# A change to a kernel

A Trainium2 kernel in Tile. Each change is traced through the code before it is run; then its result is given, and at the end why.

## The inputs

From the reference program:

~~~python
D_MODEL = 1024
BATCH = 1
SEQ = 256
DEPTH = 2
N_MIXERS = 2
N_POOL_LAYERS = (DEPTH + 1) // 2
N_MOBA_LAYERS = DEPTH // 2
POOL_WINDOWS = (2, 4, 8, 16)
N_POOL_GROUPS = len(POOL_WINDOWS)
POOL_GROUP = D_MODEL // N_POOL_GROUPS
HEAD_DIM = 64
N_HEADS = D_MODEL // HEAD_DIM
MOBA_BLOCK = 256
MOBA_TOPK = 3
Q_CHUNK = 128
NUM_BUCKETS = 32
MAX_DISTANCE = 1024
D_FF = 4 * D_MODEL
EPS = 1e-6
DEPTH_2 = 1
N_META = 16
GDN_HEADS = D_MODEL // 256
GDN_DK = 128
GDN_DV = 128
FOX_HEADS = D_MODEL // 128
FOX_DH = 64
D_MIX = GDN_HEADS * GDN_DV + FOX_HEADS * FOX_DH
CONV_K = 4
CHUNK = 64
BLOCK_Q = 128
D_FF_2 = -(-8 * D_MODEL // (3 * 256)) * 256
MASK_VALUE = -1e30
GDN_QKV = 2 * GDN_HEADS * GDN_DK + GDN_HEADS * GDN_DV
IN_SIZES = (GDN_HEADS * GDN_DK, GDN_HEADS * GDN_DK, GDN_HEADS * GDN_DV, GDN_HEADS * GDN_DV,
            GDN_HEADS, GDN_HEADS,
            FOX_HEADS * FOX_DH, FOX_HEADS * FOX_DH, FOX_HEADS * FOX_DH, FOX_HEADS)
D_IN = sum(IN_SIZES)
def setup_inputs(seed=0):
    out = dict(first_inputs(seed))
    for name, value in second_inputs(seed + 1).items():
        if name != "x":
            out[name + "_2"] = value
    return out
def setup_inputs(seed=0):
    import zlib
    import numpy as np
    out = dict(_drawn_inputs(seed))
    spreads = {}
    factors = {'norm_mix': 6.763,
     'norm_mlp': 3.533,
     'pool_scale': 3.283,
     'attn_norm_w_2': 3.532,
     'gdn_norm_w_2': 22.208,
     'ffn_norm_w_2': 12.621,
     'final_norm_w_2': 23.117,
     'fgate_b_2': 2.99}
    for name, (base, spread) in spreads.items():
        noise = np.random.default_rng([zlib.crc32(name.encode()), seed]).standard_normal(out[name].shape)
        drawn = base * np.exp(spread * noise) if base else spread * noise
        out[name] = __import__('jax').numpy.asarray(drawn.astype(out[name].dtype))
    for name, factor in factors.items():
        out[name] = (out[name] * factor).astype(out[name].dtype)
    return out
~~~

## The kernel

This version passes the check below. Parts that the changes do not touch are left out, as marked.

~~~python
import numpy as np
import concourse.bacc as bacc
import concourse.bass as bass
import concourse.tile as tile
from concourse import mybir
from concourse.bass_utils import run_bass_kernel_spmd
F32 = mybir.dt.float32
F32R = mybir.dt.float32r
I32 = mybir.dt.int32
AF = mybir.ActivationFunctionType
ALU = mybir.AluOpType
AX = mybir.AxisListType
P = 128
D = 1024
KT = D // P
S = 256
NMETA = 16
T2 = NMETA + S
DFF = 4096
DFF2 = 2816
EPS = 1e-6
NEG = -1e30
POOL_WINDOWS = (2, 4, 8, 16)
PADW = 16
NH = 16
GH = 4
FH = 8
PIECE = 1024
RSQRT_MAGIC = 1597463007.0
T5_STARTS = [0, 1, 2, 3, 4, 5, 6, 7, 8, 9, 10, 11, 12, 13, 14, 15, 16, 21, 27, 35, 46, 59, 77, 99, 128, 166, 216]
B_BAND = 0
B_EDGE = 4 * 128
B_PREV = B_EDGE + 4 * PADW
B_N = B_PREV + 4 * PADW
# ... lines 35 to 40 stand in the diff
M_TRIU = M_FMASK + T2
M_GT = M_TRIU + 128
M_N = M_GT + 128
def shape_constants():
    bd = np.zeros((P, B_N), np.float32)
    mk = np.zeros((P, M_N), np.float32)
    i = np.arange(P)
    mk[:, M_TRIU:M_TRIU + P] = i[:, None] <= i[None, :]
    mk[:, M_GT:M_GT + P] = i[:, None] > i[None, :]
    for n in range(7):
        m = 1 << n
        same = (i[:, None] // (2 * m)) == (i[None, :] // (2 * m))
# ... lines 53 to 69 left out
    return np.eye(P, dtype=np.float32), bd, mk, onehot
V_NMIX0, V_NMLP0, V_NMIX1, V_NMLP1, V_ATT, V_FFN, V_C = 0, 1, 2, 3, 4, 5, 6
# ... lines 72 to 89 left out
def interleave(main, filler, ratio=None):
    owed = 0.0
    for r in main:
        owed += r if ratio is None else ratio
# ... lines 94 to 98 left out
def build(tc, a, out, dbg=None):
    nc = tc.nc
    vec, act, pe, pool, sp = nc.vector, nc.scalar, nc.tensor, nc.gpsimd, nc.sync
    from contextlib import ExitStack
    ctx = ExitStack()
    with ctx:
# ... lines 105 to 108 left out
        work = ctx.enter_context(tc.tile_pool(name="work", bufs=2))
# ... lines 110 to 121 left out
        def raw_piece(src, name):
            cols = src.shape[1]
            r = wraw.tile([P, 2048], F32, tag="raw", name=name)
            sp.dma_start(r[:, :cols], src)
            return r
        fences = []
        def set_fences():
            traced = nc.cur_bb.bb.instructions
            fences[:] = [next(i for i in reversed(traced) if i.engine == e)
                         for e in (mybir.EngineType.DVE, mybir.EngineType.Activation)]
        def later():
            st = ExitStack()
            for f in fences:
                st.enter_context(tc.issue_after(f))
            return st
        class Chunk:
            def __init__(self, src, name, raw=None, spare=0, inmraw=0):
                self.src, self.name, self.spare, self.inmraw = src, name, spare, inmraw
                self.pieces = {}
                self.raw = {}
                if raw is not None:
                    sp.dma_start(raw[2], src)
                    self.raw[0] = raw[2]
            def piece(self, i):
                if i not in self.pieces:
                    self.piece_hi(i)
                    self.piece_lo(i)
                return self.pieces[i]
            def piece_hi(self, i):
                c0 = i // 2 * 2048
                if c0 not in self.raw:
                    n = min(2048, self.src.shape[1] - c0)
                    self.raw[c0] = raw_piece(self.src[:, c0:c0 + n], f"{self.name}_r{c0}")
                r = self.raw[c0][:, i % 2 * PIECE:(i % 2 + 1) * PIECE]
                if i < self.spare or i < self.inmraw:
                    if i < self.inmraw:
                        both = p1.tile([P, 2048], F32R, tag="mraw", name=f"{self.name}_m{i}", bufs=2)
                    else:
                        both = big_tile(f"{self.name}_p{i}", F32R)
                    hi, lo = both[:, :PIECE], both[:, PIECE:2 * PIECE]
                else:
                    hi = wsp.tile([P, PIECE], F32R, tag="whi", name=f"{self.name}_h{i}")
                    lo = wsp.tile([P, PIECE], F32R, tag="wlo", name=f"{self.name}_l{i}")
                self.pieces[i] = (hi, lo)
                with later():
                    act.activation(hi, r, AF.Copy)
            def piece_lo(self, i):
                hi, lo = self.pieces[i]
                r = self.raw[i // 2 * 2048][:, i % 2 * PIECE:(i % 2 + 1) * PIECE]
                with later():
                    vec.tensor_tensor(lo, r, hi.bitcast(F32), ALU.subtract)
# ... lines 173 to 176 left out
        def split_chunk(src, name, spare=0):
            return Chunk(src, name, spare=spare)
        def mm3(ps, l, r, first, last):
            pe.matmul(ps, l[0], r[0], start=first, stop=False)
            pe.matmul(ps, l[0], r[1], start=False, stop=False)
            pe.matmul(ps, l[1], r[0], start=False, stop=last)
        x = const.tile([P, 2, D], F32, name="x")
        vecs = const.tile([P, 15 * KT], F32, name="vecs")
# ... lines 185 to 192 left out
        def vcol(v):
            return vecs[:, v * KT:(v + 1) * KT]
        def rsqrt_col(v, n, name, rows=P):
            y = work.tile([P, n], F32, tag=f"rs_y{n}", name=f"{name}_y", bufs=4)
            h = work.tile([P, n], F32, tag=f"rs_h{n}", name=f"{name}_h", bufs=2)
            t = work.tile([P, n], F32, tag=f"rs_t{n}", name=f"{name}_t", bufs=2)
            y, h, t = y[:rows], h[:rows], t[:rows]
            vec.tensor_scalar(y.bitcast(I32), v.bitcast(I32), -0.5, RSQRT_MAGIC, ALU.mult, ALU.add)
            vec.tensor_scalar(h, v, -0.5, None, ALU.mult)
            for _ in range(3):
                if n == 1:
                    vec.scalar_tensor_tensor(t, y, y, h, ALU.mult, ALU.mult)
                else:
                    vec.tensor_tensor(t, y, y, ALU.mult)
                    vec.tensor_tensor(t, t, h, ALU.mult)
                vec.scalar_tensor_tensor(y, t, 1.5, y, ALU.add, ALU.mult)
            return y
        def square_sum(src, ss, n, name, rows=P):
            sq = work.tile([P, 512], F32, tag="sq", name=f"{name}_sq{n}", bufs=1)
            act.activation(sq[:rows], src, AF.Square, accum_out=ss[:rows, n:n + 1])
        def ss_tile(name):
            return work.tile([P, 2], F32, tag="ss", name=f"{name}_ss", bufs=4)
        def row_rstd(ss, name, rows=P):
            v = work.tile([P, 1], F32, tag="ssv", name=f"{name}_v", bufs=4)
            vec.tensor_scalar(v[:rows], ss[:rows, 0:1], ss[:rows, 1:2], D * EPS, ALU.add, ALU.add)
            return rsqrt_col(v[:rows], 1, name, rows)
        def normed(xs, ss, name, rows=P):
            y = row_rstd(ss, name, rows)
            xn = big_tile(f"{name}_xn")[:rows, :D]
# ... lines 222 to 225 left out
        def sums_of(xs, name, rows=P):
            ss = ss_tile(name)
            for n in range(2):
                square_sum(xs[:, n * 512:(n + 1) * 512], ss, n, name, rows)
            return ss
# ... lines 231 to 237 left out
        def pair_scaled(tp, scale, shift, kt, name, rows=P):
            hf = work.tile([P, T2], F32, tag="prob", name=f"{name}_hf{kt}", bufs=4)
            hf = hf[:, :2 * P].rearrange("p (k n) -> p k n", k=2)[:, :, :rows]
            for k in range(2):
                o, src = hf[:, k], tp[:, (kt + k) % 4 * P:(kt + k) % 4 * P + rows]
                col = slice(kt + k, kt + k + 1)
                if shift is None:
                    act.activation(o, src, AF.Copy, scale=scale[:, col])
                else:
                    act.activation(o, src, AF.Identity, bias=shift[:, col], scale=scale[:, col])
            return hf
        def pair_split(hf, hi, lo, c0, kt, rows=P):
# ... lines 250 to 256 left out
        def hl_tiles(name, n):
            hi = big_tile(f"{name}_hi", F32R)[:, :KT * n].rearrange("p (k n) -> p k n", k=KT)
            lo = big_tile(f"{name}_lo", F32R)[:, :KT * n].rearrange("p (k n) -> p k n", k=KT)
# ... lines 260 to 262 left out
        p1 = p1ctx.enter_context(tc.tile_pool(name="p1", bufs=1))
        def t2k(name, bufs=8):
            return p1.tile([P, 512], F32, tag="t2k", name=name, bufs=bufs)
        cact = const.tile([P, KT], F32, name="cact")
        act.activation(cact, vcol(V_C), AF.Silu)
        modcol = [const.tile([P, 4 * KT], F32, name=f"modcol{i}") for i in range(2)]
        gates = {}
        COL_OF = {0: 0, 1: 1, 3: 2, 4: 3}
        def gate_tile(i, j):
            if (i, j) not in gates:
                gates[i, j] = p1.tile([P, D], F32, tag="gate", name=f"gate{i}{j}", bufs=2)
            return gates[i, j]
        def col_bias(i, s, hf, tp):
            j = COL_OF[s] * KT + hf * 4
            b0 = (V_B + i * 4 + COL_OF[s]) * KT + hf * 4
            dst = modcol[i][:, j:j + 4]
            vec.tensor_tensor(dst, tp[:, :4], vecs[:, b0:b0 + 4], ALU.add)
            if s in (1, 4):
                nv = (V_NMIX0, V_NMLP0, V_NMIX1, V_NMLP1)[2 * i + (s == 4)] * KT + hf * 4
                vec.scalar_tensor_tensor(dst, dst, 1.0, vecs[:, nv:nv + 4], ALU.add, ALU.mult)
        def mod_units(i, s):
            units = []
            for hf in range(2):
                st = {}
                def unit(q, hf=hf, st=st):
                    r = p1.tile([P, 2048], F32, tag="mraw", name=f"wm{i}{s}{hf}{q}", bufs=2)
                    sp.dma_start(r, a["w_mod"][i, s, hf, q])
                    if q == 0:
                        st["ac"] = t2k(f"macc{i}{s}{hf}")
                    ac = st["ac"]
                    for k in range(4):
                        kt = 4 * q + k
                        w = r[:, k * 512:(k + 1) * 512]
                        if kt == 0:
                            vec.tensor_scalar(ac, w, cact[:, kt:kt + 1], None, ALU.mult)
                        else:
                            vec.scalar_tensor_tensor(ac, w, cact[:, kt:kt + 1], ac, ALU.mult, ALU.add)
# ... lines 300 to 302 left out
                    if s in COL_OF:
                        for k in range(4):
                            pe.matmul(tp[:, k:k + 1], ac[:, k * P:(k + 1) * P], ones[:, 0:1], start=True, stop=True)
                        col_bias(i, s, hf, tp)
                    else:
                        pe.matmul(tp, ones, ac, start=True, stop=True)
# ... lines 309 to 311 left out
                        vec.tensor_tensor(gate_tile(i, j)[:, hf * 512:(hf + 1) * 512], tp, brow, ALU.add)
                units += [lambda u=unit: u(0), lambda u=unit: u(1)]
            return units
        def add_to_x(ps, tok, n, gate, ss, name):
# ... lines 316 to 318 left out
            if gate is None:
                vec.tensor_tensor(xs, ps, xs, ALU.add)
            else:
                tmp = t2k(f"{name}_t")
                vec.tensor_tensor(tmp, ps, gate[:, n * 512:(n + 1) * 512], ALU.mult)
                vec.tensor_tensor(xs, tmp, xs, ALU.add)
            if ss is not None:
                square_sum(xs, ss, n, name)
        VA = {mybir.EngineType.DVE, mybir.EngineType.Activation}
        def boundary(ac, gate, scale, shift, h, c0, name, final=None, ahead=None):
            with tc.manual_schedule(engines=VA | {mybir.EngineType.PE} if ahead else VA):
                ss = [ss_tile(f"{name}{t}") for t in range(2)]
                sq = [ss_tile(f"{name}q{t}") for t in range(2)] if final is not None else ss
                src = [x[:, t] for t in range(2)]
                if final is not None:
                    src = [big_tile(f"{name}_q{t}")[:, :D] for t in range(2)]
                xn = [big_tile(f"{name}_xn{t}")[:, :D] for t in range(2)]
                tps = [None, None]
                ys = {}
                def add(t, n):
                    c = slice(n * 512, (n + 1) * 512)
                    add_to_x(ac[t, n], t, n, gate, None, f"{name}{t}{n}")
                    if final is not None:
                        vec.tensor_tensor(src[t][:, c], x[:, t, c], final[:, c], ALU.mult)
                def squares(t, n):
                    c = slice(n * 512, (n + 1) * 512)
                    square_sum(x[:, t, c], ss[t], n, f"{name}{t}")
# ... lines 346 to 364 stand in the diff
                    for kt in range(KT):
                        pe.transpose(tps[t][kt // 4][:, kt % 4 * P:(kt % 4 + 1) * P], xn[t][:, kt * P:(kt + 1) * P], ident)
                def scaled(t, kt):
                    return pair_scaled(tps[t][kt // 4], scale, shift, kt, f"{name}{t}")
                def split(hf, t, kt):
                    pair_split(hf, *h, c0 + t * P, kt)
# ... lines 371 to 382 stand in the diff
                    products(8)
                    w.piece_lo(2)
                    split(scaled(0, 0), 0, 0)
                    split(scaled(0, 2), 0, 2)
                    hf = scaled(0, 4)
                    hf2 = scaled(0, 6)
                    w.piece_hi(3)
                    add(1, 0)
                    squares(1, 0)
                    split(hf, 0, 4)
                    split(hf2, 0, 6)
                    add(1, 1)
                    squares(1, 1)
                    w.piece_lo(3)
                    normalize(1)
                    for kt in range(0, KT, 2):
                        split(scaled(1, kt), 1, kt)
                    set_fences()
# ... lines 401 to 424 stand in the diff
        inorder.__enter__()
        rows0 = big_tile("rows0")
        pool.memset(rows0[:2, :D], 1.0)
        sp.dma_start(rows0[:1, :2 * D], a["rows0"][:, :2 * D])
        rows1 = big_tile("rows1")
        sp.dma_start(rows1[:1, :2 * D], a["rows0"][:, 2 * D:4 * D])
        rows2 = big_tile("rows2")
        sp.dma_start(rows2[:1, :D], a["rows0"][:, 4 * D:])
        bands = big_tile("bands")[:, :B_N]
        sp.dma_start(bands, a["bands"])
        cbc = t2k("cbc")[:, :2 * P].rearrange("p (k n) -> p k n", k=2)
        halves = [slice(hf * 512, (hf + 1) * 512) for hf in range(2)]
        def first_tiles(where, name):
            if where == "split":
# ... lines 439 to 442 left out
        class FirstHalf:
            def __init__(self, s, hf, where):
                self.s, self.hf = s, hf
                self.ac = t2k(f"macc0{s}{hf}")
                self.ws = []
                for q in range(2):
                    rr = first_tiles(where[q], f"wm0{s}{hf}{q}")
                    src = a["w_mod"][0, s, hf, q]
                    if where[q] == "split":
                        for g in range(2):
                            sp.dma_start(rr[g], src[:, g * PIECE:(g + 1) * PIECE])
                    else:
                        sp.dma_start(rr[2], src)
                    self.ws += [rr[k // 2][:, k % 2 * 512:(k % 2 + 1) * 512] for k in range(4)]
            def products(self, shared=True):
                ac, ws = self.ac, self.ws
                if not shared:
                    vec.tensor_scalar(ac, ws[0], cact[:, 0:1], None, ALU.mult)
                    for kt in range(1, 3):
                        vec.scalar_tensor_tensor(ac, ws[kt], cact[:, kt:kt + 1], ac, ALU.mult, ALU.add)
                    return
                act.activation(ac, ws[0], AF.Copy, scale=cact[:, 0:1])
                for kt in range(1, 3):
                    pr = t2k(f"mpr0{self.s}{self.hf}{kt}")
                    act.activation(pr, ws[kt], AF.Copy, scale=cact[:, kt:kt + 1])
                    pool.tensor_tensor(ac, ac, pr, ALU.add)
            def sums(self):
                for kt in range(3, KT - 2):
                    vec.scalar_tensor_tensor(self.ac, self.ws[kt], cact[:, kt:kt + 1], self.ac, ALU.mult, ALU.add)
            def rows(self, tp):
                n, src = {0: (1, rows1[:, :D]), 1: (2, rows0[:, :D]), 2: (1, rows1[:, D:2 * D])}[self.s]
                pe.matmul(tp, ones[:n], src[:n, halves[self.hf]], start=True, stop=False)
                for kt in range(KT - 2, KT):
                    pe.matmul(tp, cbc[:, kt - KT + 2], self.ws[kt], start=False, stop=False)
                pe.matmul(tp, ones, self.ac, start=False, stop=True)
            def cols(self, tp):
                for k in range(4):
                    c = slice(k * P, (k + 1) * P)
                    for kt in range(KT - 2, KT):
                        pe.matmul(tp[:, k:k + 1], self.ws[kt][:, c], cact[:, kt:kt + 1], start=kt == KT - 2, stop=False)
                    pe.matmul(tp[:, k:k + 1], self.ac[:, c], ones[:, 0:1], start=False, stop=True)
        def pair_rstd(ss, name):
            v = work.tile([P, 2], F32, tag="ssv2", name=f"{name}_v", bufs=2)
            for t in range(2):
                vec.tensor_scalar(v[:, t:t + 1], ss[t][:, 0:1], ss[t][:, 1:2], D * EPS, ALU.add, ALU.add)
            y = rsqrt_col(v, 2, name)
# ... lines 489 to 491 left out
        for hf in range(2):
            nwp.append(mm_tile(f"nw{hf}"))
            pe.matmul(nwp[hf], ones[:1], rows0[:1, D + hf * 512:D + (hf + 1) * 512], start=True, stop=True)
        ss = [sums_of(x[:, t], f"n0{t}") for t in range(2)]
        for k in range(2):
            act.activation(cbc[:, k], ones, AF.Copy, scale=cact[:, KT - 2 + k:KT - 1 + k])
        y = pair_rstd(ss, "n0")
        h0 = [big_tile(f"h0{t}")[:, :D] for t in range(2)]
        for hf, c in enumerate(halves):
# ... lines 501 to 503 left out
        def apply():
            s, c, tp = late.pop(0)
            for t in range(2):
                vec.tensor_tensor(h0[t][:, c], h0[t][:, c], tp, ALU.mult if s else ALU.add)
        def one(s, hf, where):
            half = FirstHalf(s, hf, where)
            half.products()
# ... lines 511 to 545 left out
        one(0, 0, ("raw", "split"))
        apply()
        wp = Chunk(a["w_pool"], "wpool", first_tiles("mraw", "wpool"))
        one(1, 1, ("split", "split"))
        apply()
        wp.piece(0)
        one(0, 1, ("split", "split"))
# ... lines 553 to 556 left out
        for hf, c in enumerate(halves):
# ... lines 558 to 563 left out
        g1[0].products()
# ... lines 565 to 569 left out
        g1[1].products()
# ... lines 571 to 573 left out
        sc2 = FirstHalf(4, 0, ("split", "split"))
        sh2 = FirstHalf(3, 0, ("split", "split"))
        sc2.products()
        ss = [ss_tile(f"pool{t}") for t in range(2)]
        for hf, c in enumerate(halves):
            if hf:
# ... lines 580 to 582 left out
                sh2.products()
            vec.tensor_tensor(gate_tile(0, 0)[:, c], gate_tile(0, 0)[:, c], g1p[hf], ALU.mult)
            for t in range(2):
                add_to_x(accs[t, hf], t, hf, gates[0, 0], ss[t], f"pool{t}{hf}")
# ... lines 587 to 589 left out
        y = pair_rstd(ss, "mlp0n")
        sc2b = FirstHalf(4, 1, ("split", "mraw"))
        sh2b = FirstHalf(3, 1, ("mraw", "raw"))
        wu0 = Chunk(a["w_up_0"][0], "wu00")
        sc2b.products()
        xn0 = []
        for t in range(2):
            xn = big_tile(f"mlp0_xn{t}")[:, :D]
# ... lines 598 to 600 left out
            for kt in range(KT):
# ... lines 602 to 607 left out
        sh2b.products(False)
# ... lines 609 to 612 left out
        mod0 = (modcol[0][:, 3 * KT:4 * KT], modcol[0][:, 2 * KT:3 * KT])
# ... lines 614 to 622 left out
        set_fences()
        pending = mod_units(0, 5) + [u for s in (1, 0, 2, 4, 3, 5) for u in mod_units(1, s)]
        def ride(left):
            if len(pending) > left:
                with later():
# ... lines 628 to 630 left out
        def ws_steps(w, h, ft, ps, c0=0, n=S):
            for kt in range(KT):
                mm3(ps, w(ft * PIECE + kt * P, P), hl(h, kt, slice(c0, c0 + n)), kt == 0, kt == KT - 1)
                if kt % 4 == 3:
                    yield
        def weights_stationary(w, h, ft, ps, c0=0, n=S):
            for _ in ws_steps(w, h, ft, ps, c0, n):
                pass
        def tm_steps(w, h, tok0, m, ps):
            for kt in range(KT):
                mm3(ps, hl(h, kt, slice(tok0, tok0 + m)), w(kt * 512, 512), kt == 0, kt == KT - 1)
                if kt % 2:
                    yield
        def token_major(w, h, tok0, m, ps):
            for _ in tm_steps(w, h, tok0, m, ps):
                pass
# ... lines 647 to 653 stand in the diff
                c = k * D + n * 512
                mm3(ac[t, n], aT(j, k, t), w(c, 512), j == 0 and k == 0, j == nchunk - 1 and k == kk - 1)
            for j in range(nchunk):
                w, kk = chunk(j)
                if j < nchunk - 1:
                    for k in range(kk):
                        for t in range(2):
                            for n in range(2):
                                one(j, w, k, t, n, kk)
                            yield j
                else:
                    for k in range(kk):
# ... lines 666 to 676 stand in the diff
                try:
                    next(gen)
                except StopIteration as e:
                    return e.value
        def prefetch(w, n=4):
            def go():
                for i in range(n):
                    w.piece(i)
            return go
        def mlp(i, h, w0, wn, at):
            def act2(src, name):
                r = t2k(f"{name}r")
                act.activation(r, src, AF.Relu)
                sq = t2k(f"{name}q")
                act.activation(sq, r, AF.Square)
                return sq
            def a_tile(j):
                return big_tile(f"a{i}{j}", F32R)[:, :2048].rearrange("p (h k n) -> p h k n", h=2, k=4)
            def up_first():
                w = w0
                ab = a_tile(0)
                for t in range(2):
                    ps = mm_tile(f"up{i}0{t}")
                    token_major(w, h, t * P, P, ps)
                    sq = act2(ps, f"up{i}0{t}")
                    tp = tp_tile(f"upt{i}{t}")
                    for k in range(4):
                        pe.transpose(tp[:, k * P:(k + 1) * P], sq[:, k * P:(k + 1) * P], ident)
# ... lines 705 to 708 left out
            def up(j):
                w = w0 if j == 0 else split_chunk(a[f"w_up_{i}"][j - i], f"wu{i}{j}")
                ab = a_tile(j)
                for pr in range(2):
# ... lines 713 to 717 left out
                    sq = act2(ps, f"up{i}{j}{pr}")
                    ks = slice(2 * pr, 2 * pr + 2)
                    h_ap = ab[:, 0, ks].rearrange("p k n -> p (k n)")
                    l_ap = ab[:, 1, ks].rearrange("p k n -> p (k n)")
                    vec.tensor_copy(h_ap, sq)
                    vec.tensor_tensor(l_ap, sq, h_ap.bitcast(F32), ALU.subtract)
                return ab
            acts = {0: up_first() if i else up(0)}
            def chunk(j):
                at(j)
                if j < 7:
                    acts[j + 1] = up(j + 1)
# ... lines 730 to 736 stand in the diff
            nm = work.tile([P, 1], F32, tag="pnmax", name=f"{name}_nm", bufs=4)
            sm = work.tile([P, 1], F32, tag="psum", name=f"{name}_s", bufs=4)
            rs = work.tile([P, 1], F32, tag="prs", name=f"{name}_rs", bufs=4)
            vec.tensor_tensor_reduce(out=p, in0=ps, in1=bias, scale=1.0, scalar=-3e38, op0=ALU.add, op1=ALU.max,
                                     accum_out=m)
            vec.tensor_scalar(nm, m, -1.0, None, ALU.mult)
            act.activation(p, p, AF.Exp, bias=nm, accum_out=sm)
            vec.reciprocal(rs, sm)
            vec.tensor_scalar(p, p, rs, None, ALU.mult)
            return p
        toep = dram.tile([NH, 384], F32, name="toep")
# ... lines 748 to 758 left out
        def attention(i, h, w0, wn):
            vt = big_tile("att_v")[:, :2 * D].rearrange("p (t d) -> p t d", t=2)
            qT = big_tile("att_q")[:, :KT * S].rearrange("p (k n) -> p k n", k=KT)
            kT = big_tile("att_k")[:, :KT * S].rearrange("p (k n) -> p k n", k=KT)
            ohl = hl_tiles("att_o", S)
            toep_ap = toep[:, :]
            def values(n):
                w = split_chunk(a["w_v"][n], f"wv{n}") if n else w0
                for t in range(2):
                    ps = mm_tile(f"v{n}{t}")
                    yield from tm_steps(w, h, t * P, P, ps)
                    act.activation(vt[:, t, n * 512:(n + 1) * 512], ps, AF.Copy)
                    ride(4)
            def project(half):
                for which, dst, sc in ((0, qT, 0.125), (1, kT, 1.0)):
                    w = split_chunk(a["w_qk"][2 * which + half], f"wqk{which}{half}")
                    for pr in range(2):
                        ps = mm_tile(f"qk{which}{half}{pr}")
                        for q in range(2):
                            yield from ws_steps(w, h, 2 * pr + q, ps[:, q * S:(q + 1) * S])
# ... lines 779 to 837 left out
            def filler():
                yield from values(1)
                yield from project(1)
# ... lines 841 to 843 left out
            def wo(j, t):
# ... lines 845 to 847 left out
                for n in range(2):
                    if j == 0:
                        wops[t, n] = acc_tile(f"wo{t}{n}")
                    for k in range(4):
                        mm3(wops[t, n], hl(ohl, 4 * j + k, ts), wos[j](k * D + n * 512, 512), j == 0 and k == 0,
# ... lines 853 to 856 left out
            wn.piece(0)
            wn.piece(1)
            for _ in wo(1, 0):
                pass
            last = next(i for i in reversed(nc.cur_bb.bb.instructions) if i.engine == mybir.EngineType.PE)
            def rest():
                for j in range(2):
                    steps = wo(j, 1)
                    while True:
                        with tc.issue_after(last):
# ... lines 867 to 871 left out
            return wops, rest()
# ... lines 873 to 879 left out
        def mods(i, which):
            return [modcol[i][:, c * KT:(c + 1) * KT] for c in (2 * which + 1, 2 * which)]
        wv0 = split_chunk(a["w_v"][0], "wv0")
        ac = mlp(0, mlp0_h, wu0, wv0, lambda j: None)
        h = boundary(ac, lambda: gates[0, 1], *mods(1, 0), hl_tiles("att1", S), 0, "att1")
        wu1 = Chunk(a["w_up0"], "wu10", inmraw=2)
        ac, rest = attention(1, h, wv0, wu1)
        while len(pending) > 4:
            ride(4)
        h = boundary(ac, lambda: gates[1, 0], *mods(1, 1), hl_tiles("mlp1", S), 0, "mlp1", ahead=(rest, wu1))
        def wide_row(src, name):
            row = big_tile(name)[:, :D]
            sp.dma_start(row, src.partition_broadcast(P))
            return row
        early = {}
        def meta(j):
            if j == 5:
                early["nf"] = wide_row(a["norm_final"], "nf")
                early["u"] = hl_tiles("u", T2)
                xm = big_tile("xm")[:NMETA, :D]
                sp.dma_start(xm, a["meta"])
# ... lines 901 to 911 stand in the diff
        sp.dma_start(masks, a["masks"])
        triu = masks[:, M_TRIU:M_TRIU + P]
        gt = masks[:, M_GT:M_GT + P]
        def t4(tag, name, bufs=1):
            return p2.tile([P, GH, P], F32, tag=tag, name=name, bufs=bufs)
        def row272(name):
            return work.tile([P, T2], F32, tag="prob", name=name, bufs=4)
        CH = [(0, NMETA), (NMETA, P), (NMETA + P, P)]
        qk = big_tile("gqk").rearrange("p (h n) -> p h n", h=8)
        vz = big_tile("gv")
        gq, gk = qk[:, 0:4], qk[:, 4:8]
# ... lines 923 to 926 left out
        fvm = zb[:NMETA, 1024:1536]
        act.activation(fvm, fvp, AF.Copy)
        for t in range(2):
            ps = mm_tile(f"fv{t}")
            token_major(wfv, u, NMETA + t * P, P, ps)
            act.activation(fv[:, t], ps, AF.Copy)
        wsr = row272("wsr")[:, :KT * 16]
        wsh = p2.tile([P, KT * 16], F32R, name="wsh")
        wsl = p2.tile([P, KT * 16], F32R, name="wsl")
# ... lines 936 to 941 left out
        for kt in range(KT):
            ks = slice(kt * 16, kt * 16 + 16)
            mm3(ps[:16, :T2], (wsh[:, ks], wsl[:, ks]), (uhi[:, kt], ulo[:, kt]), kt == 0, kt == KT - 1)
# ... lines 945 to 954 left out
        def gate_chain():
# ... lines 956 to 963 left out
            for i, n in ((slice(0, 1), NMETA), (slice(1, 3), P)):
                bias = grow[:n, 0:12].unsqueeze(1).broadcast_to([n, i.stop - i.start, 12])
                vec.tensor_tensor(zz[:n, i], tp[:n, i, 4:16], bias, ALU.add)
# ... lines 967 to 975 left out
            vec.scalar_tensor_tensor(zz, zz, 0.0, lg, ALU.max, ALU.add)
            vec.tensor_scalar(beta, beta, 1.0, None, ALU.add)
            vec.reciprocal(beta, beta)
# ... lines 979 to 993 left out
        def conv_proj(chunk, dst, ci):
            w = split_chunk(a["w_in"][ci], f"wi{chunk}")
            for h in range(4):
                ps = mm_tile(f"cp{chunk}{h}")[:, :T2]
                yield from ws_steps(w, u, h, ps, 0, T2)
                cw = convw[:, ci * 4 + h]
                cb = p2.tile([P, T2 + 4], F32, tag="conv_b", name=f"cb{chunk}{h}", bufs=2)
# ... lines 1001 to 1004 left out
                for j in range(3):
                    vec.scalar_tensor_tensor(y, cb[:, j:j + T2], cw[:, j:j + 1], y, ALU.mult, ALU.add)
            act.activation(dst, dst, AF.Silu)
            yield
        hold = [big_tile(f"hold{i}")[:, :2048].rearrange("p (s h n) -> p s h n", s=4, h=GH) for i in range(2)]
# ... lines 1010 to 1025 left out
        def tmp(name, i=None, tag="tmp", bufs=6):
            if i == 0:
                return p2.tile([P, GH, NMETA], F32, tag=f"{tag}0", name=name, bufs=min(bufs, 4))
# ... lines 1029 to 1052 left out
        def gdn_keys(i):
# ... lines 1054 to 1059 left out
            for h in range(GH):
                sq = work.tile([P, 512], F32, tag="sq", name=f"{nm}sq{h}", bufs=1)
                act.activation(sq[:c, :P], ktp[:c, h * P:(h + 1) * P], AF.Square,
                               accum_out=ssk[:c, i * GH + h:i * GH + h + 1])
            if i < 2:
                kd = st["kd"] = hold[0][:, i]
                vec.tensor_tensor(kd[:c], ps3(ktp, c, P), st["dec"][:c, :, c - 1:c].broadcast_to([c, GH, P]), ALU.mult)
            yield
        def gdn_norms():
            vec.tensor_scalar(ssk, ssk, EPS, None, ALU.add)
            rk = rsqrt_col(ssk, 3 * GH, "grk")
# ... lines 1071 to 1079 left out
        def gdn_system(i):
# ... lines 1081 to 1087 left out
            at = st["at"] = hold[1][:, i - 1] if i else tmp(f"{nm}at", 0, "at", 1)
# ... lines 1089 to 1092 left out
        def gdn_inverse(i):
# ... lines 1094 to 1102 left out
            N = st["N"] = hold[1][:, 1 + i] if i else tmp(f"{nm}N", 0, "N", 1)
# ... lines 1104 to 1106 left out
            while (1 << n) < c:
# ... lines 1108 to 1116 left out
                for up, dn in blocks:
# ... lines 1118 to 1126 left out
                for up, dn in blocks:
                    for h in range(GH):
                        pe.matmul(xps[dn, h], am[up, h, dn], T[up, h, :w], start=True, stop=True)
                    act.activation(X[dn, :, :w], xps[dn], AF.Copy)
                yield
                yps = ps3(acc_tile(f"{nm}Y{n}"), c, w)
                for up, dn in blocks:
                    for h in range(GH):
                        pe.matmul(yps[up, h], X[dn, h, :w], N[dn, h, dn], start=True, stop=True)
                    vec.tensor_tensor(N[up, :, dn], N[up, :, dn], yps[up], ALU.subtract)
                yield
                n += 1
        def gdn_values(i):
# ... lines 1140 to 1146 left out
            vs = st["vs"] = t4("vs", f"{nm}vs", 2) if i else hold[0][:, 2]
            vec.tensor_tensor(vs[:c], ps3(vtp, c, P), bh(st["sk"][:c], c), ALU.mult)
            yield
            if i:
# ... lines 1151 to 1163 left out
                vec.tensor_scalar(vq, sqp[:, 0:GH], EPS, EPS * P * P, ALU.add, ALU.mult)
                yield
        def gdn_state(i):
# ... lines 1167 to 1172 left out
            if real:
# ... lines 1174 to 1176 left out
                for h in range(GH):
                    vec.scalar_tensor_tensor(x0[:, h], kS[:, h * P:(h + 1) * P], eg[:, 8 + h:9 + h], x0[:, h],
                                             ALU.mult, ALU.add)
# ... lines 1180 to 1191 left out
            if i < 2:
# ... lines 1193 to 1195 left out
                if real:
                    for h in range(GH):
                        vec.scalar_tensor_tensor(S0[:, h], S0[:, h], eg[:, h:h + 1], sps[:, h * P:(h + 1) * P],
                                                 ALU.mult, ALU.add)
                else:
                    state[0] = hold[0][:, 3]
                    vec.tensor_copy(state[0].rearrange("p h n -> p (h n)"), sps)
                yield
        def gdn_out(i):
# ... lines 1205 to 1212 left out
            vec.tensor_tensor(o1, ps3(ops, P, P), o1, ALU.add)
# ... lines 1214 to 1216 left out
            for h in range(GH):
                sq = work.tile([P, 512], F32, tag="sq", name=f"{nm}so{h}", bufs=1)
                act.activation(sq[:, :P], o[:, h], AF.Square, accum_out=ms[:, h:h + 1])
            vv = small("vv")
            vec.tensor_tensor(vv, st["vv"], ms, ALU.add)
            ro = rsqrt_col(vv, GH, f"{nm}ro")
# ... lines 1223 to 1234 left out
        def delta_gate():
# ... lines 1236 to 1238 left out
            for t in range(2):
                ps = mm_tile(f"z{t}")
                yield from tm_steps(w, u, NMETA + t * P, P, ps)
# ... lines 1242 to 1244 left out
        def fox_qk():
            pool.memset(qa[64:66], 1.0)
            pool.memset(ka[64:66], 1.0)
            sp.dma_start(qa[65:66], fcd[0:1][:, :, NMETA:])
            sp.dma_start(ka[64:65], fcd[1:2])
            for ci, dst, c0, n, sc in ((3, qa, NMETA, S, 0.125), (4, ka, 0, T2, 1.0)):
                w = split_chunk(a["w_in"][ci], f"wi{ci}")
                for ft in range(4):
                    ps = mm_tile(f"fqk{ci}{ft}")[:, :n]
                    yield from ws_steps(w, u, ft, ps, c0, n)
                    for e in range(2):
                        act.activation(dst[:64, 2 * ft + e], ps[64 * e:64 * e + 64], AF.Copy, scale=sc)
        def fox_heads():
            st = {}
            def scores(h):
                ps = mm_tile(f"fs{h}")
                offs = (0, NMETA + P)
                for t in range(2):
                    n = NMETA + P * (t + 1)
# ... lines 1264 to 1266 left out
                for t in range(2):
                    n = NMETA + P * (t + 1)
                    st[h].append(softmax_rows(ps[:, offs[t]:offs[t] + n], masks[:, M_FMASK + T2 - n:M_FMASK + T2], n,
                                              f"fm{h}{t}"))
            def transposes(h):
# ... lines 1272 to 1276 left out
                for t in range(2):
                    pe.transpose(tp[:, t * P:(t + 1) * P], pp[t][:, NMETA:NMETA + P], ident)
                for t in range(2):
                    pe.transpose(tp[:NMETA, S + t * P:S + (t + 1) * P], pp[t][:, :NMETA], ident)
                bt = po[:, S + e * P:S + (e + 1) * P]
                pe.transpose(bt, pp[1][:, NMETA + P:], ident)
                pt = p2.tile([P, 3 * P], F32, tag="pT", name=f"fpT{h}", bufs=2)
                pm = p2.tile([P, S], F32, tag="pm", name=f"fpM{h}", bufs=2)[:NMETA]
                act.activation(pt[:, :S], tp[:, :S], AF.Copy)
                act.activation(pt[:, S:S + P], bt, AF.Copy)
                vec.tensor_copy(pm, tp[:NMETA, S:])
# ... lines 1288 to 1318 left out
        def early_gates():
            yield from gate_chain()
# ... lines 1321 to 1327 left out
        def gdn():
            for i in range(3):
                yield from paced(gdn_keys(i), R_PREP)
            yield from paced(gdn_norms(), R_PREP)
            for i in range(3):
                yield from paced(gdn_system(i), R_PREP)
            def rest():
                while "conv" not in done:
                    yield
                for i in range(3):
                    yield from gdn_values(i)
                yield from gdn_state(0)
            yield from paced(alternate(*(gdn_inverse(i) for i in range(3)), rest()), R_INV)
            yield from paced(gdn_state(1), R_ST)
            yield from until("z")
            yield from paced(alternate(gdn_state(2), gdn_out(1)), R_ST)
            yield from paced(gdn_out(2), R_ST)
        def mixed(j, k, t):
            src = out_tile(("ofox", "ogdn")[j])
            return src[:, 0, k, t * P:(t + 1) * P], src[:, 1, k, t * P:(t + 1) * P]
        wg0 = split_chunk(a["w_gu0"], "wgu0")
        wo = rows_steps(2, lambda j: (split_chunk(a["w_out"][1 - j], f"wout{j}", spare=3 * j), 4), mixed, "wout",
                        prefetch(wg0), (tp_tile, mm_tile))
        def fox():
            yield from conv_proj(2, gv, 2)
            yield from conv_proj(0, gq, 0)
            done.add("conv")
            yield from fox_qk()
            def z():
                yield from delta_gate()
# ... lines 1358 to 1363 left out
        ac = drain(wo)
        fh = boundary(ac, None, vcol(V_FFN), None, hl_tiles("f", S), 0, "f")
        NJ = DFF2 // 256
# ... lines 1367 to 1401 left out
        ac = drain(rows_steps(NJ, fchunk, lambda j, k, t: (facts[j][:, 0, k, t * P:(t + 1) * P],
                                                           facts[j][:, 1, k, t * P:(t + 1) * P]), "fd", None))
        ss = [ss_tile(f"fd{t}") for t in range(2)]
# ... lines 1405 to 1490 left out
~~~

## The check

Each version is built for the chip and then run in the instruction-level simulator with its race detector on. The run must end, and the outputs must be finite and agree with the reference within bounds. A version can fail by a data race, a semaphore race, a deadlock, NaN or inf, wrong values, a read of memory that it has not written, or a refusal by the build. The simulator fills memory that was never written with NaN and refuses most reads of bytes that still belong to an earlier tile. Tile gives a tile its slot at its first write; tiles of one tag take their slots in the order in which the code first writes them, while other ready work may be reordered; a deadlock over slots is found when the kernel is built.

## Change 1, to the kernel above

~~~diff
--- before.py
+++ after.py
@@ -35,6 +35,7 @@
 R_GATE = 1.0
 R_WO = 0.4
 R_HOLD = 5
+R_HOLDU = 7
 R_PREP, R_INV, R_ST = 0.9,0.6,2.0
 M_LVL = 0
 M_FMASK = 7 * 128
@@ -346,19 +347,20 @@
                     if final is not None:
                         square_sum(src[t][:, c], sq[t], n, f"{name}q{t}")
                 def normalize(t):
-                    y = row_rstd(ss[t], f"{name}{t}")
+                    z = work.tile([P, 1], F32, tag="y32", name=f"{name}y32{t}", bufs=4)
                     if final is not None:
-                        v = work.tile([P, 1], F32, tag="ssw", name=f"{name}w{t}", bufs=4)
-                        vec.tensor_scalar(v, sq[t][:, 0:1], sq[t][:, 1:2], 1024.0, ALU.add, ALU.mult)
-                        vec.tensor_scalar(v, v, y, y, ALU.mult, ALU.mult)
-                        vec.tensor_scalar(v, v, D * EPS, None, ALU.add)
-                        y2 = rsqrt_col(v, 1, f"{name}z{t}")
-                        vec.tensor_scalar(y, y, 32.0, None, ALU.mult)
-                        ys[t] = y
-                        vec.tensor_scalar(y2, y2, y, None, ALU.mult)
-                        y = y2
-                    z = work.tile([P, 1], F32, tag="y32", name=f"{name}y32{t}", bufs=4)
-                    vec.tensor_scalar(z, y, 32.0, None, ALU.mult)
+                        v = work.tile([P, 2], F32, tag="ssw", name=f"{name}w{t}", bufs=4)
+                        r = work.tile([P, 1], F32, tag="ssv", name=f"{name}r{t}", bufs=4)
+                        vec.tensor_scalar(v[:, 0:1], ss[t][:, 0:1], ss[t][:, 1:2], D * EPS, ALU.add, ALU.add)
+                        vec.reciprocal(r, v[:, 0:1])
+                        vec.tensor_scalar(v[:, 1:2], sq[t][:, 0:1], sq[t][:, 1:2], 1024.0, ALU.add, ALU.mult)
+                        vec.tensor_scalar(v[:, 1:2], v[:, 1:2], r, D * EPS, ALU.mult, ALU.add)
+                        y = rsqrt_col(v, 2, f"{name}z{t}")
+                        vec.tensor_scalar(z, y[:, 0:1], y[:, 1:2], 1024.0, ALU.mult, ALU.mult)
+                        ys[t] = y[:, 0:1]
+                    else:
+                        y = row_rstd(ss[t], f"{name}{t}")
+                        vec.tensor_scalar(z, y, 32.0, None, ALU.mult)
                     vec.tensor_scalar(xn[t][:, :512], src[t][:, :512], z, None, ALU.mult)
                     act.activation(xn[t][:, 512:], src[t][:, 512:], AF.Copy, scale=z)
                     tps[t] = [tp_tile(f"{name}_tp{t}{g}") for g in range(2)]
@@ -371,12 +373,34 @@
                 def products(n):
                     for _ in range(n):
                         next(ahead[0], None)
+                def order_u():
+                    for kt in range(0, KT, 2):
+                        split(scaled(0, kt), 0, kt)
+                    normalize(1)
+                    for kt in range(0, KT, 2):
+                        split(scaled(1, kt), 1, kt)
+                    set_fences()
+                    with later():
+                        for t in range(2):
+                            vec.tensor_scalar(x[:, t], src[t], ys[t], 32.0, ALU.mult, ALU.mult)
                 add(0, 0)
                 squares(0, 0)
                 add(0, 1)
                 squares(0, 1)
                 if ahead:
                     w = ahead[1]
+                    if final is not None:
+                        products(R_HOLDU)
+                        w.piece_hi(3)
+                        add(1, 0)
+                        add(1, 1)
+                        normalize(0)
+                        squares(1, 0)
+                        squares(1, 1)
+                        w.piece_lo(3)
+                        products(8)
+                        order_u()
+                        return h
                     products(R_HOLD)
                     w.piece_hi(2)
                     normalize(0)
@@ -401,24 +425,20 @@
                     return h
                 normalize(0)
                 add(1, 0)
+                split(scaled(0, 0), 0, 0)
                 squares(1, 0)
                 add(1, 1)
-                hf = scaled(0, 0)
+                hf1 = scaled(0, 2)
                 squares(1, 1)
-                split(hf, 0, 0)
-                split(scaled(0, 2), 0, 2)
+                split(hf1, 0, 2)
                 hf = scaled(0, 4)
                 hf2 = scaled(0, 6)
+                split(hf, 0, 4)
                 normalize(1)
-                split(hf, 0, 4)
                 split(hf2, 0, 6)
                 for kt in range(0, KT, 2):
                     split(scaled(1, kt), 1, kt)
             set_fences()
-            if final is not None:
-                with later():
-                    for t in range(2):
-                        vec.tensor_scalar(x[:, t], src[t], ys[t], None, ALU.mult)
             return h
         inorder = tc.manual_schedule(engines={mybir.EngineType.SP, mybir.EngineType.DVE, mybir.EngineType.Activation,
                                               mybir.EngineType.Pool})
@@ -647,7 +667,7 @@
         def split_to(dst_hi, dst_lo, src):
             act.activation(dst_hi, src, AF.Copy)
             vec.tensor_tensor(dst_lo, src, dst_hi.bitcast(F32), ALU.subtract)
-        def rows_steps(nchunk, chunk, aT, name, before_last, tiles=None):
+        def rows_steps(nchunk, chunk, aT, name, before_last, tiles=None, hold=False):
             tiles = tiles or (acc_tile, acc_tile)
             ac = {(t, n): tiles[t](f"{name}{t}{n}") for t in range(2) for n in range(2)}
             def one(j, w, k, t, n, kk):
@@ -666,11 +686,16 @@
                         w.piece(k)
                     if before_last:
                         before_last()
-                    for t in range(2):
+                    def last(t):
                         for n in range(2):
                             for k in range(kk):
                                 one(j, w, k, t, n, kk)
-                        yield j
+                                if k % 2:
+                                    yield j
+                    yield from last(0)
+                    if hold:
+                        return ac, last(1)
+                    yield from last(1)
             return ac
         def drain(gen):
             while True:
@@ -730,7 +755,7 @@
                 return split_chunk(a["w_down"][i, j], f"wd{i}{j}", spare=(4, 2)[i] if j == 7 else 0), 4
             return drain(rows_steps(8, chunk, lambda j, k, t: (acts[j][:, 0, k, t * P:(t + 1) * P],
                                                                acts[j][:, 1, k, t * P:(t + 1) * P]),
-                                    f"dn{i}", prefetch(wn)))
+                                    f"dn{i}", prefetch(wn, (4, 3)[i]), hold=i > 0))
         def softmax_rows(ps, bias, n, name):
             p = work.tile([P, T2], F32, tag="prob", name=f"{name}_p", bufs=4)[:, :n]
             m = work.tile([P, 1], F32, tag="pmax", name=f"{name}_m", bufs=4)
@@ -901,11 +926,13 @@
                 transposed_h(normed(xm, sums_of(xm, "um", NMETA), "um", NMETA), vcol(V_ATT), None, *early["u"], 0, "um",
                              NMETA)
         wfv = split_chunk(a["w_zv"][1], "wfv")
-        ac = mlp(1, h, wu1, wfv, meta)
+        ac, rest = mlp(1, h, wu1, wfv, meta)
         u = uhi, ulo = early["u"]
         fvp = mm_tile("fvm")[:NMETA]
-        token_major(wfv, u, 0, NMETA, fvp)
-        boundary(ac, lambda: gates[1, 1], vcol(V_ATT), None, u, NMETA, "u", early["nf"])
+        def ahead():
+            yield from rest
+            yield from tm_steps(wfv, u, 0, NMETA, fvp)
+        boundary(ac, lambda: gates[1, 1], vcol(V_ATT), None, u, NMETA, "u", early["nf"], ahead=(ahead(), wfv))
         p1ctx.close()
         p2 = ctx.enter_context(tc.tile_pool(name="p2", bufs=1, reuse_waits="tile"))
         masks = p2.tile([P, M_N], F32, name="masks")
~~~

### Trace

1. Hunks in order.
- `R_HOLDU = 7`: a new step count.
- `normalize`: `z` (tag `y32`) is declared first; the final path uses `v` [P,2] (tag `ssw`), `r` (tag `ssv`), one `rsqrt_col(v, 2, ...)` (tags `rs_y2`, `rs_h2`, `rs_t2`); `ys[t]` loses its factor 32.
- `boundary`: new `order_u` and a branch for `ahead` with `final`; touches `ac[1, n]`, `wfv` piece 3 (`whi`, `wlo`, `raw`), `tps`, `x`.
- Plain path of `boundary`: reordered; the final rescale of `x` is removed.
- `rows_steps`: new `hold`; `last(t)` yields at odd `k`; `last(1)` can be returned unrun.
- `mlp`: prefetch of 3 pieces and `hold` for `i = 1`.
- Call site: the `fvp` matmuls move into the generator `ahead()`, after `rest`.

2. Arithmetic. Does `z` keep its value? Let s = `ss0 + ss1 + D*EPS`. Old: y = s^-1/2, v = 1024·sq·y² + D·EPS, y2·32y, then ×32, so z = 1024·y·y2. New: `r` = 1/s, `v[:, 1:2]` = 1024·sq·r + D·EPS, and `z = y0 · y1 · 1024.0`. The two agree. Old `ys` = 32y; new `x = src · y0 · 32.0` in `order_u`, also equal. Both columns of `v` are written before `rsqrt_col` reads them. The n = 2 path is the `tensor_tensor` branch with all operands [P,2] fp32 in SBUF from partition 0. Each `tensor_scalar` has at most one pointer scalar, and it is fp32, so the one-dtype rule holds.

3. Small slots. `rs_y2` has `bufs=4`; `ys[0]` and `ys[1]` hold two until the final rescale, and the `pair_rstd` results were consumed long before. `rs_h2` and `rs_t2` have `bufs=2` and are dead when each `rsqrt_col` ends. `ss` holds 4 tiles in 4 slots as before. `z` gets its slot at its write, after `y`. No tag runs over.

4. The removed rescale. Only the `"u"` call passes `final`, and it now passes `ahead`, so it returns through `order_u`. The calls `"att1"` and `"f"` have `final = None` and lose nothing. `order_u` writes `x[:, t]` after `squares(1, 1)` read it; Tile orders that write after the read by tile access.

5. Counting `products`. `last(1)` with `kk = 4`: n=0 yields after k=1 and k=3, n=1 likewise, 4 yields. `tm_steps` yields after kt = 1, 3, 5, 7: 4 yields. Calls of `next`: 1 to 4 emit all of `ac[1,0]` and `ac[1,1]`, with `stop` at `k == kk - 1` (j = 7). Call 5 emits kt 0,1 of `fvp`, call 6 kt 2,3, call 7 kt 4,5. So `products(7)` completes both accumulators before `add(1, 0)` and `add(1, 1)` are traced. `products(8)`: the first call emits kt 6,7 with `stop`, the rest fall to the `None` default.

6. Which `wfv` pieces do those steps need? `w(kt * 512, 512)` with `PIECE = 1024`: kt 0,1 → piece 0, kt 2,3 → piece 1, kt 4,5 → piece 2, kt 6,7 → piece 3. The prefetch made pieces 0 to 2. `piece_hi(3)` registers `self.pieces[3]` and writes hi; `piece_lo(3)` writes lo before `products(8)` traces kt 6,7. Raw: `c0 = 3 // 2 * 2048 = 2048`, already loaded by piece 2, columns 1024:2048. No piece is read before its write. `Chunk.__call__` is left out.

7. Weight slots. For i = 1, j = 7, `spare = 2`: down pieces 0,1 sit in big tiles, pieces 2,3 in `whi`/`wlo`. The pool size of `wsp` is left out. The passing code prefetched 4 `wfv` pieces while 2 down pieces were live, all before the manual block. Now 2 + 3 = 5 are live at the prefetch. `piece_hi(3)` comes after `products(7)`, which has traced every reader of down pieces 2,3. If a slot must be freed, it comes from matmuls that need nothing from the ACT or DVE work behind it. A wait of a prefetched piece on `last(1)` would need fewer than 5 slots, and `last(1)` reads only `acts[7]` and down pieces, whose splits are traced before the prefetch. No cycle appears.

8. PE in manual order. PE queue: `last(1)`, `fvp` kt 0–5, transposes of `normalize(0)`, `fvp` kt 6,7, transposes of `normalize(1)`. ACT: `squares(0, ·)`, `piece_hi(3)`, half of `xn[0]`, `squares(1, ·)`, `scaled`. DVE: `add(0, ·)`, `add(1, ·)`, `normalize(0)`, `piece_lo(3)`, splits. Each consumer is traced after its producer. `later()` ties piece 3 to the fences of the `"mlp1"` boundary, which lie earlier. `set_fences()` inside the manual block takes the last traced DVE and ACT instructions, which precede the rescale.

9. The open `fvp` group. Transposes run between kt 5 and kt 6. Could they clear its written-bits? The Trainium skill, page PSUM — Partial Sum Buffer, states that a start clears bits over the bank holding the output only. `fvp` is an `mm_tile`, the transposes go to `tp_tile`s, and two live tiles never share a bank. The sum continues intact.

10. PSUM slots. `fvp` took its slot before the boundary in the old code and stays until `act.activation(fvm, fvp, AF.Copy)`; it now takes it slightly later in the same span. `tps[1]` needs `tps[0]` released if the tag has two slots: `order_u` traces all four `scaled(0, kt)` before `normalize(1)`. In the plain path `scaled(0, 6)` also still precedes `normalize(1)`.

11. `fvp` reads `u` columns 0:16, written by `meta(5)`. The splits write columns from `c0 = 16`, traced after kt 6,7, so any tile-level order points forward. `prob` slots: `order_u` holds one `hf` at a time; the plain path holds at most 2 of 4.

12. Extra yields. With `kk = 4`, `last` yields 4 times per `t` instead of once, 8 against 2. `mlp(0)` and `"fd"` are drained, with `hold` false, returning `ac`. `wo` may be paced by left-out lines 1358 to 1363; more yields per matmul slow its advance, and the count for j = 0 is unchanged, so no `mixed` read moves earlier. `drain(wo)` finishes it. With `hold`, `drain` returns the pair unpacked as `ac, rest`; the closure keeps j = 7, `w` and `kk`.

13. Weighing. No fault is shown by the printed lines. The riskiest new access is the read of `wfv` piece 3 by `fvp` kt 6,7, closed by `w.piece_lo(3)` standing before `products(8)` and by `R_HOLDU = 7` stopping at kt 5. The remaining risk is a slot deadlock in pools whose sizes are left out. The version is expected to pass.

Verdict before the run: it passes the check (chance of passing: 85 in 100).

### Result

The version passed the check.

## Why change 1 passed

A near version read memory that it had not written, or went out of bounds:

~~~text
RuntimeError: Attempt to read data for sbuf tensor wfv_l3_5754 (id: 945) accessed memory that's potentially conflicting with
  - wd17_l2_5643 (line 165, 
~~~

From that version to this one (the hunks that bear on the fault; 4 others are left out):

~~~diff
--- before.py
+++ after.py
@@ -36,5 +36,5 @@
 R_WO = 0.4
 R_HOLD = 5
-R_HOLDU = 6
+R_HOLDU = 7
 R_PREP, R_INV, R_ST = 0.9,0.6,2.0
 M_LVL = 0
@@ -395,7 +393,11 @@
                         products(R_HOLDU)
                         w.piece_hi(3)
+                        add(1, 0)
+                        add(1, 1)
                         normalize(0)
+                        squares(1, 0)
+                        squares(1, 1)
+                        w.piece_lo(3)
                         products(8)
-                        w.piece_lo(3)
                         order_u()
                         return h
~~~

The place most likely to break is `wfv` piece 3. The prefetch for the second `mlp` makes only 3 pieces, so piece 3 is split inside `boundary`. `piece_hi(3)` sets `self.pieces[3]` and writes only hi. The rule comes from the code: `if i not in self.pieces:` then skips the split, so lo must be traced by hand before its first reader. `tm_steps` reads `w(kt * 512, 512)`, which is piece 3 at kt 6 and 7 with `PIECE = 1024`. With `R_HOLDU = 7`, four calls of `next` finish `last(1)` and three cover kt 0 to 5; `w.piece_lo(3)` then stands before `products(8)`, whose first call traces kt 6 and 7.

The near version has `products(8)` before `w.piece_lo(3)`. With `R_HOLDU = 6` and the yields as printed in this version, its second call reaches kt 6 and 7, and `mm3` reads lo unwritten. The message matches: it names a read of `wfv_l3` in memory conflicting with `wd17_l2`, the lo of down piece 2 under the same tag `wlo`. The reader is likely the first `fvp` matmul at kt 6 that uses lo. On a chip those stale weights would likely corrupt `fvp` (not run).

The trace in hindsight. The forecast was right. Step 6 decided it, with the yield count of step 5: piece 3 is first read at kt 6, after `w.piece_lo(3)`. Step 6 rested on the left-out `Chunk.__call__`, step 7 on the left-out size of `wsp`, step 10 on the unseen slot count of `tp_tile`, and step 12 on left-out pacing of `wo`, where "no `mixed` read moves earlier" was a guess. The pass settles the slot deadlock doubt, since the kernel built and ended, and shows the values within bounds in the simulator; it settles nothing about the chip.

To carry over. When a weight piece is split by hand in two calls and the first call marks it as made, count the generator's yields to find the first matmul that reads the piece, and check that the write of the second half is traced before it.
